# A change to a kernel

A Trainium2 kernel in raw Bass. Each change is traced through the code before it is run; then its result is given, and at the end why.

## The inputs

From the reference program:

~~~python
D_MODEL = 1024
BATCH = 1
SEQ = 128
DEPTH = 2
DEC_BATCH = 1
DEC_SEQ = 512
PAST_LEN = 128
GRID_W = 64
N_EVEN = (DEPTH + 1) // 2
N_ODD = DEPTH // 2
CHUNK = 128
Q_BLOCK = 128
EPS = 1e-6
RET_HEADS = 8
RET_DK = 64
RET_DV = 128
RET_Q = RET_HEADS * RET_DK
RET_V = RET_HEADS * RET_DV
SSM_D_INNER = 1024
SSM_HEADDIM = 64
SSM_HEADS = SSM_D_INNER // SSM_HEADDIM
SSM_GROUPS = 4
SSM_RATIO = SSM_HEADS // SSM_GROUPS
SSM_STATE = 128
SSM_XBC = SSM_D_INNER + 2 * SSM_GROUPS * SSM_STATE
HYB_IN = 2 * RET_Q + 2 * RET_V + SSM_D_INNER + SSM_XBC + SSM_HEADS
HYB_MIX = RET_V + SSM_D_INNER
ATT_HEADS = 16
ATT_KV_HEADS = 4
ATT_RATIO = ATT_HEADS // ATT_KV_HEADS
ATT_HD = 64
ATT_QKV = (ATT_HEADS + 2 * ATT_KV_HEADS) * ATT_HD
ROT_FREQS = ATT_HD // 4
ROPE_BASE = 10000.0
FFN_HIDDEN = 2816
kernel_name = 'hybrid_retention_ssd_gqa_prefix_dit_step'
~~~

The reference program's inputs, by name, type and shape:

~~~text
x_prompt: float32 [1, 128, 1024]
x_sample: float32 [1, 512, 1024]
state_ret: float32 [1, 1, 2, 8, 64, 128]
state_ssm: float32 [1, 1, 2, 16, 128, 64]
cache_attn_k: float32 [1, 1, 128, 4, 64]
cache_attn_v: float32 [1, 1, 128, 4, 64]
c: float32 [1, 1024]
c_ctx: float32 [1024]
w_mod: float32 [2, 1024, 6144]
b_mod: float32 [2, 6144]
norm_mix: float32 [2, 1024]
norm_ffn: float32 [2, 1024]
ffn_w_up: float32 [2, 1024, 5632]
ffn_conv_w: float32 [2, 3, 5632]
ffn_conv_b: float32 [2, 5632]
ffn_w_down: float32 [2, 2816, 1024]
hyb_w_in: float32 [1, 1024, 6160]
hyb_w_out: float32 [1, 2048, 1024]
ret_log_decay: float32 [1, 2, 8]
ret_gn_gain: float32 [1, 1024]
ssm_conv_w: float32 [1, 3, 2048]
ssm_conv_b: float32 [1, 2048]
ssm_a_log: float32 [1, 2, 16]
ssm_dt_bias: float32 [1, 2, 16]
ssm_d: float32 [1, 2, 16]
ssm_norm_gain: float32 [1, 1024]
attn_w_qkv: float32 [1, 1024, 1536]
attn_q_gain: float32 [1, 64]
attn_k_gain: float32 [1, 64]
attn_w_o: float32 [1, 1024, 1024]
~~~

## The kernel

This version passes the check below. Parts that the changes do not touch are left out, as marked.

~~~python
import concourse.bass as bass
from concourse import mybir
from contextlib import ExitStack
D_MODEL, SEQ, DEC, PAST = 1024, 128, 512, 128
KT = D_MODEL // 128
FFN = 2816
FT = FFN // 128
PARTS = [8, 7, 7]
FIRST = [0, 8, 15]
NCH = 5
TOK = 644
HALF = TOK // 2
COL = [0, 130, 258, 386, 514]
PROMPT, SAMPLE = (0, 128), (130, 642)
EMPTY = (128, 642)
RH, RDK, RDV = 8, 64, 128
SH, SG, SR, SN, SP_ = 16, 4, 4, 128, 64
AH, AG, AR, AD = 16, 4, 4, 64
# ... lines 19 to 21 left out
C_ID, C_TRIF, C_TRIB, C_NEGF, C_NEGB, C_IJF, C_IJB, C_ONES, C_ID2 = [128 * n for n in range(9)]
C_COMB = C_ID2 + 64
C_SIGN = C_COMB + 2
C_RPOS = C_SIGN + 1
C_EPS = C_RPOS + 4
C_ID32 = C_EPS + 1
C_ALL = C_ID32 + 32
# ... lines 29 to 59 left out
    both = np.stack([cos, sin], 0).reshape(2, 4, 128, 64)
    return np.ascontiguousarray(both.transpose(2, 0, 1, 3)).astype(np.float32)
def build(nc, a, o):
    F32, F32R = mybir.dt.float32, mybir.dt.float32r
    ACT, ALU, AX = mybir.ActivationFunctionType, mybir.AluOpType, mybir.AxisListType
    ds = bass.ds
    ADD, SUB, MUL, MAX, MIN = ALU.add, ALU.subtract, ALU.mult, ALU.max, ALU.min
    class Stage:
        pass
    stages, order = {}, []
# ... lines 70 to 72 left out
        s.u0 = sum(t.M for t in order)
        s.f0 = sum(t.M for t in order if t.fm)
        stages[name] = s
# ... lines 76 to 99 left out
    tp_base, tpf_base, n, full = {}, {}, 0, 0
# ... lines 101 to 103 left out
        tp_base[name], tpf_base[name] = n, full
# ... lines 105 to 107 left out
    with ctx:
        sems = {}
        def S(name):
            if name not in sems:
                sems[name] = ctx.enter_context(nc.semaphore(name))
            return sems[name]
        def sb(name, shape, dt=F32):
            return ctx.enter_context(nc.sbuf_tensor(name, shape, dt))
        cst = sb("cst", [128, C_ALL])
        ident = cst[:, C_ID:C_ID + 128]
        tri = [cst[:, C_TRIF:C_TRIF + 128], cst[:, C_TRIB:C_TRIB + 128]]
        ones = cst[:, C_ONES:C_ONES + 128]
        eps = cst[:, C_EPS:C_EPS + 1]
# ... lines 121 to 126 left out
        modrow_at = nc.sbuf_base
# ... lines 128 to 132 left out
        ssmgain, gngain = sb("ssmgain", [128, KT]), sb("gngain", [128, KT])
# ... lines 134 to 137 left out
        mv, rsd = sb("mv", [128, RH, NCH, 2]), sb("rsd", [128, RH, NCH])
        warm = sb("warm", [128, 1])
        ssq, rs = sb("ssq", [128, TOK]), sb("rs", [128, 2, NCH])
        hf2 = sb("hf2", [128, 2, TOK])
        u_sb = sb("u_sb", [128, 2, TOK])
        t_at = nc.sbuf_base
        t_sb = sb("t_sb", [128, 2, TOK])
        sq, tn = u_sb, t_sb
        dtp = sb("dtp", [128, 3])
        lrow, lpair = sb("lrow", [128, 16]), sb("lpair", [128, 2, 4])
        drow, dsum = sb("drow", [128, 2, SH]), sb("dsum", [128, SH])
        qkgain = sb("qkgain", [128, 2, 64])
        H_BYTES = 2 * KT * TOK * 4
        h_hi, h_lo = sb("h_hi", [128, KT, TOK], F32R), sb("h_lo", [128, KT, TOK], F32R)
        H0 = nc.sbuf_base - H_BYTES
        A0 = nc.sbuf_base
        arena = sb("arena", [128, (nc.sbuf_bytes_remaining - 64) // 4])
        A_BYTES = (arena.shape[1]) * 4
        class Region:
            def __init__(self, at, size):
                self.at, self.end = at, at + size
            def __call__(self, name, shape, dt=F32):
                n = 4
                for k in shape[1:]:
                    n *= k
                n = -(-n // 32) * 32
                assert self.at + n <= self.end, (name, self.at + n - self.end)
                t = nc.alloc_sbuf_tensor_at(name, shape, dt, offset=self.at)
                self.at += n
                return t
        A = Region(A0, A_BYTES)
        xsy = A("xsy", [128, KT, TOK])
        mark = A.at
# ... lines 171 to 195 left out
        A = Region(mark, A0 + A_BYTES - mark)
        qkT = A("qkT", [128, 8, TOK])
        kTM, vTM = A("kTM", [128, NCH, 512]), A("vTM", [128, NCH, 1024])
        gT = A("gT", [128, KT, TOK])
        sT2 = u_sb
        zs = hf2
        W = Region(mark + KT * TOK * 4, 28672)
        mrawB, maccB = W("mrawB", [128, 2, UNIT]), W("maccB", [128, 2, 2, 512])
# ... lines 204 to 219 stand in the diff
        vtok = A("vtok", [128, NCH, 256])
        vpast = A("vpast", [128, 256])
        mark = A.at
        PT = A("PT", [128, 2, NCH, AR, 128])
# ... lines 224 to 239 left out
        A = Region(A0, A_BYTES)
        hid_hi, hid_lo = A("hid_hi", [128, 8, TOK], F32R), A("hid_lo", [128, 8, TOK], F32R)
        ps = ctx.enter_context(nc.psum_tensor("ps", [128, 8, 512], F32))
        def pj(f):
            return ps[:, 2 * (f % 2):2 * (f % 2) + 2, 0:HALF]
        flat = ps[:, :, :].rearrange("p b c -> p (b c)")
        TP = flat[:, 2048:2048 + 640].rearrange("p (c t) -> p c t", c=NCH)
# ... lines 247 to 249 left out
        def tile(t, k):
            return t[:, ds(k, 1), :].rearrange("p a c -> p (a c)")
        def chunk(c):
            return slice(COL[c], COL[c] + 128)
# ... lines 254 to 269 left out
        MA = stages["modA"].M
# ... lines 271 to 293 left out
        def pe_tile(pe, s, r, k, i, f, X, low=None):
            for n, (w, v) in enumerate(((w_hi, X[0]), (w_lo, X[0]), (w_hi, X[1]))):
                if n == 2 and low:
                    pe.wait_ge(*low)
                for hh in range(2):
                    last = pe.matmul(pj(f)[:, hh, :], w[:, i % 2, k * 128:(k + 1) * 128], v[:, k, hh * HALF:(hh + 1) * HALF],
                                     start=(k == 0 and n == 0), stop=(k == s.K - 1 and n == 2))
            return last
        def pe_unit(pe, s, r, j, X, used=None):
            b, f = s.u0 + r, s.f0 + r
            pe.wait_ge(S("w_lo"), b + 1 - MA + 2 * j)
            if f >= 2 or not isinstance(j, int):
                pe.wait_ge(S(f"pj_read{f % 2}"), f // 2 + j)
            for k in range(s.K):
                last = pe_tile(pe, s, r, k, b, f, X)
                if used and k < s.K - 1:
                    last.then_inc(S(used), 1)
            last.then_inc(S("pe_unit"), 1)
# ... lines 312 to 315 left out
        def pe_begin(pe, s, r):
            b, f = s.u0 + r, s.f0 + r
            pe.wait_ge(S("w_lo"), b + 1 - MA)
            if f >= 2:
                pe.wait_ge(S(f"pj_read{f % 2}"), f // 2)
        def pe_first(pe, units, X, ready):
# ... lines 322 to 328 left out
            for n, k in steps:
# ... lines 330 to 332 left out
                low = None
                if n == 0:
                    low = (S(ready[0]), ready[1] + k + 1)
# ... lines 336 to 344 left out
        def tp_read(s, r):
            return S(f"pj_read{(s.f0 + r) % 2}")
        def all_read(eng, f):
            for q in range(2):
                if (f + 1 - q) // 2:
                    eng.wait_ge(S(f"pj_read{q}"), (f + 1 - q) // 2)
        def tp_free(pe, t):
            pe.wait_ge(S("tp_read"), t)
        def tp_full(eng, t):
            eng.wait_ge(S("tp_full"), t + 1)
        H, HID = (h_hi, h_lo), (hid_hi, hid_lo)
# ... lines 356 to 414 left out
        QA = 8
# ... lines 416 to 460 left out
        def pe_mod_sum(pe, q0, q1):
            pe.wait_ge(S("mod_part"), q1)
            n = 8 * (q1 - q0)
            for t in range(4):
                last = pe.matmul(B7[32 * t:32 * t + 32, COLS0:COLS0 + n].rearrange("p (q g b) -> p q g b", g=2, b=4),
                                 cst[:, C_ID32:C_ID32 + 32], part[:, q0:q1, :, t:16:4], start=True, stop=True)
            last.then_inc(S("mod_cols"), 1)
        def dve_mod(dve, name, cols):
            t0, t1, parts = PARTS_OF[name]
            n = {"modA": 0, "modB": 2, "modC": 3, "modD": 5}[name]
            dve.wait_ge(S("mod_cols"), cols)
            if n:
                src = B7[:, COLS0:COLS0 + 2 * (t1 - t0)].rearrange("p (q g b) -> p q b g", g=2, b=4)
                dve.tensor_tensor(ALL_MODS[:, t0:t1, :].rearrange("p (q b) g -> p q b g", b=4), src,
                                  ALL_BIAS[:, t0:t1].rearrange("p (q b) -> p q b", b=4).unsqueeze(3).to_broadcast([128, (t1 - t0) // 4, 4, 2]),
                                  ADD).then_inc(S("mod"), 1)
            else:
                src = B7[:, COLS0 + 2 * t0:COLS0 + 2 * t1].rearrange("p (m g) -> p m g", g=2)
                dve.tensor_tensor(ALL_MODS[:, t0:t1, :], src,
                                  ALL_BIAS[:, t0:t1].unsqueeze(2).to_broadcast([128, t1 - t0, 2]), ADD).then_inc(S("mod"), 1)
            dve.wait_ge(S("mod"), n + 1)
            for l, w in parts:
                part = modT[:, l, (3 * w + 1) * KT:(3 * w + 2) * KT, :]
                ins = dve.scalar_tensor_tensor(gains[:, l, w, :, :], part, 1.0,
                                               norms[:, l, w, :].unsqueeze(2).to_broadcast([128, KT, 2]), ADD, MUL)
            if parts:
                ins.then_inc(S("mod"), 1)
                dve.wait_ge(S("mod"), n + 2)
# ... lines 489 to 491 left out
        APPLIED = ["norm00", "normS", "retT", "norm01", "norm10", "norm11"]
        WIDE = [p for p in NORMS if p != "normS"]
# ... lines 494 to 565 left out
        def act_warm(act):
            act.activation(warm[:, :], eps, ACT.Sqrt)
# ... lines 568 to 574 left out
        GROUPS = ((PROMPT, 0), (SAMPLE, 128))
        def dve_apply(dve, name, src, scale, shift, hook=None):
            n0, wide = KT * APPLIED.index(name), name in WIDE
# ... lines 578 to 588 left out
            def low(k):
                dve.wait_ge(S("h_hi"), n0 + k + 1)
                for (c0, c1), at in GROUPS:
                    hi = h_hi[:, k, c0:c1].bitcast(F32)
                    if shift is None:
                        ins = dve.tensor_tensor(h_lo[:, k, c0:c1], tn[:, k % 2, c0:c1], hi, SUB)
                    else:
                        ins = dve.scalar_tensor_tensor(h_lo[:, k, c0:c1], tn[:, k % 2, c0:c1], shift(k, int(at > 0)), hi, ADD, SUB)
                ins.then_inc(S("h_ready"), 1)
# ... lines 598 to 608 left out
        def act_apply(act, name, scale=None, shift=None, hook=None, used=None):
# ... lines 610 to 625 left out
        def hready(name):
            return ("h_ready", KT * APPLIED.index(name))
        def act_conv_in(act, s, r, j, cw):
# ... lines 629 to 631 left out
            act.activation(two(u_sb[:, r % 2, :]), pj(s.f0 + r), ACT.Copy).then_inc(S("cv_u"), 1)
            act.activation(two(t_sb[:, r % 2, :]), pj(s.f0 + r), ACT.Identity, bias=cw[:, r + 4 * j, 3:4] if isinstance(j, int) else cw[:, ds(r + 4 * j, 1), 3],
                           scale=cw[:, r + 4 * j, 1:2] if isinstance(j, int) else cw[:, ds(r + 4 * j, 1), 1]).then_inc(tp_read(s, r), 1)
        def dve_conv(dve, s, r, j, cw):
# ... lines 636 to 638 left out
            dve.wait_ge(tp_read(s, r), f // 2 + 1 + 2 * j)
            dve.scalar_tensor_tensor(t_sb[:, p, 1:TOK], u_sb[:, p, 0:TOK - 1], w(0), t_sb[:, p, 1:TOK],
                                     MUL, ADD).then_inc(S("cv_mid"), 1)
            dve.wait_ge(S("cv_mid"), c + 1 + 4 * j)
            dve.scalar_tensor_tensor(t_sb[:, p, 0:TOK - 1], u_sb[:, p, 1:TOK], w(2), t_sb[:, p, 0:TOK - 1],
                                     MUL, ADD).then_inc(S("cv_done"), 1)
# ... lines 645 to 652 left out
        def pe_T(pe, name, i, src, ready):
# ... lines 654 to 657 left out
            last.then_inc(S("tp_full"), 1)
        def dve_T(dve, name, i, dst):
            tp_full(dve, tpf_base[name] + i)
            dve.tensor_copy(dst, TP).then_inc(S("tp_read"), 1)
        PIECES = [(0, 0, 0, 128, 0), (1, 0, 130, HALF, 130), (1, 1, 0, 320, HALF)]
        def dve_residual(dve, s, r, gate, first=False):
            evac_wait(dve, s, r, 0)
            out = pj(s.f0 + r)
            for g, hh, a0, a1, c0 in PIECES:
                xs_ = x[:, r, c0:c0 + a1 - a0]
                ins = dve.scalar_tensor_tensor(xs_, out[:, hh, a0:a1], gate(r, g), xs_, MUL, ADD)
# ... lines 669 to 679 stand in the diff
                    if r == s.M - 2:
# ... lines 681 to 691 stand in the diff
                if not norm or r < s.M - 1:
                    dve_split(dve, s.u0 + r + 2)
# ... lines 694 to 700 stand in the diff
                    hooks[r]()
                if norm and 0 < r < s.M - 1:
                    dve_add_square(dve, norm, r - 1)
        def pe_stage(pe, s, X, ready=None, hooks=None):
            if ready and s.name != "wo_ret":
                pe_first(pe, ((s, 0), (s, 1)), X, ready)
            elif ready:
                pe_first(pe, ((s, 0),), X, ready)
                pe_unit(pe, s, 1, 0, X)
            if hooks:
                for r in range(2 if ready else 0, s.M):
                    if r in hooks:
                        hooks[r]()
                    pe_unit(pe, s, r, 0, X)
                return
            with pe.Fori(1 if ready else 0, s.M // 2) as j:
                for r in range(2):
                    pe_unit(pe, s, r, j, X)
        def act_up(act, s, l):
            cw = fconv[:, l, 2 * FIRST[s.part]:2 * (FIRST[s.part] + PARTS[s.part]), :]
            def body(r, j):
# ... lines 722 to 725 left out
                if r % 2:
                    act.wait_ge(S("cv_done"), s.c0 + r + 4 * j)
                    act.activation(t_sb[:, 0, :], t_sb[:, 0, :], ACT.Silu).then_inc(S("hid_silu"), 1)
                    act.wait_ge(S("hid_mul"), p + 1 + 2 * j)
                    act.activation(tile(hid_hi, r // 2 + 2 * j), hf2[:, 0, :], ACT.Copy).then_inc(S("hid_hi"), 1)
            for_units(act, s, body)
        def dve_up(dve, s, l):
            cw = fconv[:, l, 2 * FIRST[s.part]:2 * (FIRST[s.part] + PARTS[s.part]), :]
            def body(r, j):
                dve_split(dve, s.u0 + r + 2, j)
                dve_conv(dve, s, r, j, cw)
                if r % 2:
                    p = s.p0 + r // 2
                    dve.wait_ge(S("hid_silu"), p + 1 + 2 * j)
                    dve.wait_ge(S("cv_done"), s.c0 + r + 1 + 4 * j)
# ... lines 741 to 764 left out
            dve.tensor_copy(ident_r[:, :], ident).then_inc(S("set"), 1)
            dve.tensor_copy(id2_r[:, :], cst[:, C_ID2:C_ID2 + 64]).then_inc(S("set"), 1)
            dve.tensor_scalar(nid2_r[:, :], cst[:, C_ID2:C_ID2 + 64], -1.0, None, MUL).then_inc(S("set"), 1)
            dve.tensor_copy(neg_r[:, :, :], cst[:, C_NEGF:C_NEGF + 256].rearrange("p (d c) -> p d c", d=2)).then_inc(S("set"), 1)
# ... lines 769 to 771 left out
            dve.tensor_tensor(dtp[:, 2:3], dtp[:, 1:2], cst[:, C_SIGN:C_SIGN + 1], MUL).then_inc(S("set"), 1)
            dve.tensor_tensor(dsum[:, :], drow[:, 0, :], drow[:, 1, :], ADD).then_inc(S("set"), 1)
# ... lines 774 to 1139 left out
        KV = [(0, 0), (1, 0), (0, 1), (0, 2), (0, 3), (1, 4), (1, 3), (1, 2)]
        def pe_ret_in(pe):
            qk, v, g_ = stages["qk"], stages["v"], stages["g"]
# ... lines 1143 to 1169 left out
        def act_ret_in(act):
            for name in ("qk", "v", "g"):
                s = stages[name]
                if name == "v":
                    act.wait_ge(S("sq_add"), SQ0["normS"] + KT)
                for r in range(7 if name == "g" else 8):
# ... lines 1176 to 1180 left out
                    elif name == "v":
                        if r >= 2:
                            act.wait_ge(S("tp_full"), tpf_base["v"] + r - 1)
# ... lines 1184 to 1186 left out
                    ins.then_inc(tp_read(s, r), 1)
                    if name == "qk" and r == 2:
                        act_root(act, "normS")
        def act_last_g(act):
# ... lines 1191 to 1193 left out
            act.activation(two(gT[:, 7, :]), pj(s.f0 + 7), ACT.Silu).then_inc(tp_read(s, 7), 1)
        def dve_ret_in(dve):
            for n, name in enumerate(("qk", "v", "g")):
                s = stages[name]
                for r in range(7 if name == "g" else 8):
# ... lines 1199 to 1202 left out
                    elif 4 <= i < 12:
                        dve_T(dve, "v", i - 4, vTM[:, :, (i - 4) * 128:(i - 3) * 128])
                    if name == "qk" and r == 2:
                        dve_rstd(dve, "normS")
                    if n + r == 0:
                        dve.wait_ge(S("st_ssm0"), 32)
# ... lines 1209 to 1356 stand in the diff
        def pool_tables(pool):
            pool.wait_ge(S("ld_small"), 16 * N_SMALL)
            pool.wait_ge(S("ld_rope"), 16)
            gq, gk = qkgain[:, 0, :], qkgain[:, 1, :]
            pool.tensor_scalar(gq, gq, AD ** -0.5, 1.0, MUL, MUL).then_inc(S("tab"), 1)
# ... lines 1362 to 1373 left out
        def pool_rope(pool):
            pool.wait_ge(S("tab"), 2)
            for m, i in enumerate(CHAIN):
                tab = tabk if i < 2 else tabq
                pool.wait_ge(S("tp_read"), tp_base["qkv"] + i + 1)
# ... lines 1379 to 1390 left out
                pool.tensor_tensor(rt1[:, :, :], rt1[:, :, :], rt2[:, :, :], ADD).then_inc(S("roped"), 1)
# ... lines 1392 to 1502 left out
                    dve.tensor_copy(vtok[:, :, (i - 10) * 128:(i - 9) * 128], TP).then_inc(S("tp_read"), 1)
# ... lines 1504 to 1593 left out
        def act_att(act):
            t0, f0 = tp_base["att"], tpf_base["att"]
# ... lines 1596 to 1601 left out
            def put(n):
                g, c, r = place(n)
                u, nb = n // AR, blocks(c)[1] - blocks(c)[0]
# ... lines 1605 to 1635 left out
        def dve_att(dve):
            t0, f0 = tp_base["att"], tpf_base["att"]
# ... lines 1638 to 1644 left out
            def put(n):
                g, c, r = place(n)
                u, nb = n // AR, blocks(c)[1] - blocks(c)[0]
# ... lines 1648 to 1650 left out
                dve.tensor_copy(PT[:, u % 2, 0:nb, r, :], TP[:, 0:nb, :]).then_inc(S("tp_read"), 1)
# ... lines 1652 to 1669 left out
            dve.tensor_copy(vtok[:, :, 128:256], TP).then_inc(S("tp_read"), 1)
# ... lines 1671 to 1685 left out
        def pool_att(pool):
            for u in range(N_ATT // AR):
# ... lines 1688 to 1691 left out
                pool.tensor_tensor(dg[:, u % 2, :, :], ident.unsqueeze(1).to_broadcast([128, AR, 128]),
                                   prs[:, at:at + AR].unsqueeze(2).to_broadcast([128, AR, 128]), MUL).then_inc(S("at_d"), 1)
        def gate(l, part):
            return lambda k, g: modcol(l, part, k, g)
# ... lines 1696 to 1700 left out
        def _(sp):
# ... lines 1702 to 1707 left out
            for u in range(MA):
# ... lines 1709 to 1711 left out
                if u == 4:
                    sp.dma_start(cst[:, :], a["consts"]).then_inc(S("ld_cst"), 16)
# ... lines 1714 to 1717 left out
            for s in order[1:]:
                if s.name == "xs":
                    for r in range(8):
                        sp_unit(sp, s, r, 0)
                        if r == 1:
# ... lines 1723 to 1735 stand in the diff
                            i += 1
                        late = s.u0 + r - 4
# ... lines 1738 to 1744 stand in the diff
                    continue
                if s.name == "kk":
                    sp_mod(sp, m)
                    assert m == 79
                    sp.wait_ge(S("mod_part"), 20)
                    sp.wait_ge(S("h_ready"), KT * (APPLIED.index("retT") + 1))
# ... lines 1751 to 1766 left out
            for r in range(KT):
                sp.wait_ge(tp_read(s, r), (s.f0 + r) // 2 + 1)
# ... lines 1769 to 1771 left out
        def _(act):
# ... lines 1773 to 1778 left out
            act_ssd(act)
            act_z(act)
            act.wait_ge(S("st_ssm0"), 32)
# ... lines 1782 to 1796 stand in the diff
                act_up(act, stages[f"up0{n}"], 0)
                act_out_stage(act, stages[f"dn0{n}"], "norm10" if n == 2 else None)
            act_root(act, "norm10")
            act_apply(act, "norm10", gain(1, 0), gate(1, 0), lambda: act_split(act, stages["dn02"].u0 + 9))
# ... lines 1801 to 1811 left out
        def _(dve):
# ... lines 1813 to 1823 left out
            dve_ssd(dve)
            dve_z(dve)
            dve_ret_in(dve)
# ... lines 1827 to 1837 stand in the diff
                dve_up(dve, stages[f"up0{n}"], 0)
                dve_out_stage(dve, stages[f"dn0{n}"], gate(0, 5), "norm10" if n == 2 else None, None,
                              {6: lambda: dve_mod(dve, "modD", MA // 4 + 3)} if n == 2 else {})
# ... lines 1841 to 1847 left out
            for n in range(3):
                dve_up(dve, stages[f"up1{n}"], 1)
                dve_out_stage(dve, stages[f"dn1{n}"], gate(1, 5))
        @block.gpsimd
# ... lines 1852 to 1857 stand in the diff
        @block.tensor
        def _(pe):
            pe_modA(pe)
            pe_ssd_in(pe)
            pe_ssd(pe)
            pe_z(pe)
# ... lines 1864 to 1871 stand in the diff
                s = stages[f"up0{n}"]
                pe_stage(pe, s, H, hready("norm01") if n == 0 else None)
                pe_stage(pe, stages[f"dn0{n}"], HID, ("hid_ready", s.p0),
                         {6: lambda: pe_mod_sum(pe, 8, 20)} if n == 2 else None)
# ... lines 1876 to 1901 left out
def kernel(x_prompt, x_sample, state_ret, state_ssm, cache_attn_k, cache_attn_v, c, c_ctx,
# ... lines 1903 to 1909 left out
    A = {}
    xf = np.zeros((128, KT, TOK), f32)
    xf[:, :, PROMPT[0]:PROMPT[1]] = _feat(x_prompt[0]).transpose(0, 2, 1)
    xf[:, :, SAMPLE[0]:SAMPLE[1]] = _feat(x_sample[0]).transpose(0, 2, 1)
    A["x"] = xf
# ... lines 1915 to 1920 stand in the diff
    A["norms"] = _feat(np.stack([norm_mix, norm_ffn], 1))
    w = hyb_w_in[0]
    dt = np.zeros((D_MODEL, 128), f32)
    for at in range(0, 128, 32):
# ... lines 1925 to 1937 left out
    for at in range(0, 128, 64):
# ... lines 1939 to 1957 left out
    ins, arrays = {}, {}
# ... lines 1959 to 1961 left out
        ins[name] = nc.dram_tensor(f"in_{name}", v.shape, f, kind="ExternalInput").ap()
# ... lines 1963 to 1967 left out
    s_ret = r["out_s_ret"].reshape(2, 64, 2, 4, 128).transpose(2, 3, 0, 1, 4).reshape(1, 1, 2, RH, RDK, RDV)
# ... lines 1969 to 1972 left out
~~~

## The check

Each version is built for the chip and then run in the instruction-level simulator with its race detector on. The run must end, and the outputs must be finite and agree with the reference within bounds. A version can fail by a data race, a semaphore race, a deadlock, NaN or inf, wrong values, a read of memory that it has not written, or a refusal by the build. The simulator fills memory that was never written with NaN and refuses most reads of bytes that still belong to an earlier tile. The race detector takes semaphore waits and drains, with what follows from them, as order. Queue order serves between TensorE's matmuls and transposes, except in the row-tile case below; on another engine it does not order a compute instruction's write after an earlier compute instruction's read, whatever the distance. It also counts as data races, when nothing orders them, two engines on one PSUM bank and 32-partition quadrant, reads included; two matmuls from different row tiles of one tiling mode into one bank and quadrant; and two Pool instructions in which different Q7 cores both read or both write the same 16 partitions, the cores being counted from each operand's start partition. A wait on an engine's compute instruction covers its earlier compute instructions. Most reads of SBUF or PSUM bytes last written under another tensor's name are refused, padding included.

## Change 1, to the kernel above

~~~diff
--- before.py
+++ after.py
@@ -204,16 +204,22 @@
         flipB = W("flipB", [128, UNIT])
         flipA = nc.alloc_sbuf_tensor_at("flipA", [128, UNIT], F32, offset=t_at)
         part = Region(A0 + A_BYTES - 2560, 2560)("part", [128, 20, 2, 16])
-        yret = Region(A0, mark - A0)("yret", [128, NCH, 1024])
-        B = Region(H0, H_BYTES)
-        mTf, mTb = B("mTf", [128, RH, 128]), B("mTb", [128, RH, 128])
-        PTr = B("PTr", [128, 2, NCH, 128])
+        B = Region(A0, mark - A0)
+        mTf = B("mTf", [128, RH, 128])
+        mTb = nc.alloc_sbuf_tensor_at("mTb", [128, RH, 128], F32, offset=B.at)
+        yv = B("yv", [128, 2, 2, NCH, 128])
         kw = B("kw", [128, 2, NCH, 128])
-        Sr = B("Sr", [128, 4, 2, 128])
-        s0r, soutr = B("s0r", [128, 4, 2, 128]), B("soutr", [128, 2, 4, 128])
-        rdec = B("rdec", [128, 4, 16])
-        rtot = B("rtot", [128, 2, 4])
-        bst = B("bst", [128, RH, NCH, 6])
+        rdec, rtot = B("rdec", [128, 4, 16]), B("rtot", [128, 2, 4])
+        bst, nb = B("bst", [128, 2, NCH, 6]), B("nb", [128, RH, NCH])
+        PTr = nc.alloc_sbuf_tensor_at("PTr", [128, 2, NCH, 128], F32, offset=H0 + 6 * TOK * 4)
+        Sr = nc.alloc_sbuf_tensor_at("Sr", [128, 3, 2, 128], F32, offset=H0 + (KT + 6) * TOK * 4)
+        soutr = nc.alloc_sbuf_tensor_at("soutr", [128, 2, 4, 128], F32, offset=modrow_at)
+        def over(t):
+            return t[:, :, :].rearrange("p a c -> p (a c)")[:, 0:1024]
+        Dq = over(u_sb).rearrange("p (n d t) -> p n d t", n=4, d=2)
+        qd = over(t_sb).rearrange("p (d c t) -> p d c t", d=2, c=4)
+        s0r = over(hf2).rearrange("p (n d v) -> p n d v", n=4, d=2)
+        pos = cst[:, C_NEGF:C_NEGF + 256].rearrange("p (d t) -> p d t", d=2)
         A = Region(A0, A_BYTES)
         Q2 = A("Q2", [128, AH, TOK - 4], F32R)
         K2h, K2l = A("K2h", [128, AG, 6, 128], F32R), A("K2l", [128, AG, 6, 128], F32R)
@@ -669,11 +675,13 @@
                 if first and g and not hh:
                     ins.then_inc(S("res_a"), 1)
             ins.then_inc(tp_read(s, r), 1)
-        def act_out_stage(act, s, norm=None):
+        def act_out_stage(act, s, norm=None, hooks={}):
             for r in range(s.M):
                 evac_wait(act, s, r, 0)
                 if not norm or r < s.M - 1:
                     act_split(act, s.u0 + r + 2)
+                if r in hooks:
+                    hooks[r]()
                 if norm:
                     f = s.f0 + r
                     act_square(act, norm, r, x[:, r, :], (tp_read(s, r), f // 2 + 1), (S("res_a"), WIDE.index(norm) if r == s.M - 1 else 0))
@@ -681,11 +689,12 @@
                         act_warm(act)
         LATE = [("wo_ret", r) for r in range(7)]
         for n, k in enumerate((8, 8, 5)):
-            LATE += [(f"up0{n}", r) for r in range(1, 2 * PARTS[n], 2)] + [(f"dn0{n}", r) for r in range(k)]
-        assert len(LATE) == 82 - 4 * QA
+            LATE += [(f"up0{n}", r) for r in range(2 * PARTS[n]) if r % 2 or (n == 1 and r in (4, 10))] + [(f"dn0{n}", r) for r in range(k)]
+        EARLY = 28
+        assert len(LATE) == 80 - EARLY
         def dve_late(dve, s, r):
             if (s.name, r) in LATE:
-                dve_mod_unit(dve, 4 * QA - 2 + LATE.index((s.name, r)))
+                dve_mod_unit(dve, EARLY + LATE.index((s.name, r)))
         def dve_out_stage(dve, s, gate, norm=None, units=None, hooks={}):
             all_read(dve, s.f0)
             for r in range(s.M):
@@ -694,7 +703,7 @@
                 else:
                     dve_add_square(dve, norm, r - 1)
                 dve_residual(dve, s, r, gate, norm and r == s.M - 1)
-                if units is not None:
+                if units is not None and units + r < EARLY:
                     dve_mod_unit(dve, units + r)
                 dve_late(dve, s, r)
                 if r in hooks:
@@ -1209,148 +1218,245 @@
                         dve.wait_ge(S("st_ssm1"), 32)
                     if 8 * n + r < 22:
                         dve_mod_unit(dve, 8 * n + r)
-        def act_ret_setup(act):
-            act.wait_ge(S("pe_unit"), stages["wo_ssm"].u0 + 8)
-            for d, (m, at) in enumerate(((mTf, C_IJF), (mTb, C_IJB))):
-                for h in range(RH):
-                    last = act.activation(m[:, h, :], cst[:, at:at + 128], ACT.Exp, scale=lrow[:, d * 8 + h:d * 8 + h + 1])
+        R = (flat[:, 1024:1664].rearrange("p (c t) -> p c t", c=NCH), flat[:, 0:640].rearrange("p (c t) -> p c t", c=NCH))
+        KVR = flat[:, 3072:4096].rearrange("p (n v) -> p n v", n=8)
+        def act_decay_masks(act, d):
+            if d == 0:
+                act.wait_ge(S("h_ready"), KT * (APPLIED.index("normS") + 1))
+            for h in range(RH):
+                last = act.activation((mTf, mTb)[d][:, h, :], cst[:, (C_IJF, C_IJB)[d]:(C_IJF, C_IJB)[d] + 128], ACT.Exp,
+                                      scale=lrow[:, d * 8 + h:d * 8 + h + 1])
             last.then_inc(S("ret_set"), 1)
+        def act_decay_rows(act):
             for n in range(4):
-                last = act.activation(rdec[:, n, :], lrow[:, :], ACT.Exp, scale=cst[:, C_RPOS + n:C_RPOS + n + 1])
-            act.activation(rtot[:, :, :], lpair[:, :, :], ACT.Exp, scale=128.0).then_inc(S("ret_set"), 1)
-        def dve_ret_setup(dve):
-            dve.wait_ge(S("ret_set"), 1)
+                act.activation(rdec[:, n, :], lrow[:, :], ACT.Exp, scale=cst[:, C_RPOS + n:C_RPOS + n + 1])
+            act.activation(rtot[:, :, :], lpair[:, :, :], ACT.Exp, scale=128.0)
+            act.wait_ge(S("ld_pos"), 16)
+            for p in range(4):
+                for d in range(2):
+                    last = act.activation(Dq[:, p, d, :], pos[:, d, :], ACT.Exp, scale=lpair[:, d, p:p + 1])
+            last.then_inc(S("ret_set"), 1)
+        def act_state_load(act):
+            act.wait_ge(S("mod_part"), 6)
+            act.dma_start(s0r, a["s_ret"]).then_inc(S("ld_s0r"), 16)
+        def act_kw(act, p):
+            act.wait_ge(S("ret_set"), 3)
+            if p:
+                act.wait_ge(S("ret_kv"), p)
+            else:
+                act.wait_ge(S("tp_read"), tp_base["v"] + 8)
+            for d in range(2):
+                for e in range(2):
+                    h = 2 * p + e
+                    last = act.activation(kw[:, d, :, 64 * e:64 * e + 64], kTM[:, :, 64 * h:64 * h + 64], ACT.Copy,
+                                          scale=rdec[:, 2 + d, h + 8 * d:h + 8 * d + 1])
+            last.then_inc(S("ret_kw"), 1)
+        def dve_decay_masks(dve):
+            dve.wait_ge(S("ret_set"), 2)
             for d, m in enumerate((mTf, mTb)):
                 dve.tensor_tensor(m[:, :, :], m[:, :, :], tri[d].unsqueeze(1).to_broadcast([128, RH, 128]),
                                   MUL).then_inc(S("ret_m"), 1)
             dve.wait_ge(S("ret_m"), 2)
             dve.tensor_tensor(mTf[:, :, :], mTf[:, :, :], mTb[:, :, :], ADD).then_inc(S("ret_m"), 1)
-        def pe_ret(pe):
-            all_read(pe, stages["wo_ssm"].f0 + 8)
-            pe.wait_ge(S("tp_read"), tp_base["normS"] + 1)
+        def pool_ret(pool):
+            pool.wait_ge(S("mod_part"), 7)
             for p in range(4):
                 if p:
-                    pe.wait_ge(S("ret_rd"), 4 * p)
+                    pool.wait_ge(S("ret_y"), 2 * p)
                 else:
-                    pe.wait_ge(S("mod"), 3)
+                    pool.wait_ge(S("ret_set"), 3)
+                pool.tensor_tensor(qd, qkT[:, p:p + 1, 130:642].rearrange("p a (c t) -> p a c t", c=4).to_broadcast([128, 2, 4, 128]),
+                                   Dq[:, p, :, :].unsqueeze(2).to_broadcast([128, 2, 4, 128]), MUL).then_inc(S("ret_q"), 1)
+        def pe_ret_scores(pe, p, heads):
+            for c in range(NCH):
+                for e in heads:
+                    rows = slice(64 * e, 64 * e + 64)
+                    last = pe.matmul(R[e][:, c, :], tile(qkT, 4 + p)[rows, chunk(c)], tile(qkT, p)[rows, chunk(c)],
+                                     start=True, stop=True)
+                    if c == NCH - 1:
+                        last.then_inc(S("ret_s"), 1)
+        def pe_ret_states(pe, p):
+            pe.wait_ge(S("ret_kw"), p + 1)
+            if p:
+                pe.wait_ge(S("ret_rec"), 6 * p)
+                pe.wait_ge(S("ret_so"), p)
+            for n, (d, c) in enumerate(KV):
                 for e in range(2):
-                    rows = slice(64 * e, 64 * e + 64)
-                    out = flat[:, 1024 * e:1024 * e + 640].rearrange("p (c t) -> p c t", c=NCH)
-                    for c in range(NCH):
-                        last = pe.matmul(out[:, c, :], tile(qkT, 4 + p)[rows, chunk(c)], tile(qkT, p)[rows, chunk(c)],
-                                         start=True, stop=True)
-                    last.then_inc(S("ret_s"), 1)
-                pe.wait_ge(S("ret_kw"), 4 * p + 4)
-                for n, (d, c) in enumerate(KV):
-                    for e in range(2):
-                        last = pe.matmul(flat[64 * e:64 * e + 64, 2048 + n * 128:2048 + (n + 1) * 128],
-                                         kw[:, d, c, 64 * e:64 * e + 64], vTM[:, c, ds(p * 256 + 128 * e, 128)],
-                                         start=True, stop=True)
-                last.then_inc(S("ret_kv"), 1)
+                    h = 2 * p + e
+                    last = pe.matmul(KVR[64 * e:64 * e + 64, n, :], kw[:, d, c, 64 * e:64 * e + 64], vTM[:, c, 128 * h:128 * h + 128],
+                                     start=True, stop=True)
+            last.then_inc(S("ret_kv"), 1)
+        def pe_ret_turn(pe, h):
+            pe.wait_ge(S("ret_nrm"), h + 1)
+            tp_free(pe, tp_base["retT"] + h)
+            for c in range(NCH):
+                last = pe.transpose(TP[:, c, :], yv[:, h // 2 % 2, h % 2, c, :], ident)
+            last.then_inc(S("tp_full"), 1)
+        def pe_ret_out(pe, p):
+            for c in range(NCH):
                 for e in range(2):
-                    rows = slice(64 * e, 64 * e + 64)
-                    pe.wait_ge(S("ret_pt"), 2 * p + e + 1)
-                    out = flat[:, 1024 * e:1024 * e + 640].rearrange("p (c t) -> p c t", c=NCH)
-                    for c in range(NCH):
-                        last = pe.matmul(out[:, c, :], PTr[:, e, c, :], vTM[:, c, ds(p * 256 + 128 * e, 128)],
-                                         start=True, stop=True)
-                    last.then_inc(S("ret_y"), 1)
-                    if e == 0:
-                        pe.wait_ge(S("ret_rec"), 8 * p + 8)
-                    else:
-                        pe.wait_ge(S("ret_rd"), 4 * p + 2)
-                    for c in range(1, NCH):
-                        last = pe.matmul(flat[:, 3072 + (c - 1) * 256:3072 + c * 256], tile(qkT, p)[rows, chunk(c)],
-                                         Sr[rows, c - 1, :, :].rearrange("p d v -> p (d v)"), start=True, stop=True)
-                    last.then_inc(S("ret_i"), 1)
-        def act_ret(act):
-            act.wait_ge(S("tp_read"), tp_base["v"] + 8)
-            act.wait_ge(S("ret_set"), 2)
-            act.wait_ge(S("h_ready"), KT * (APPLIED.index("normS") + 1))
-            with act.Fori(0, 4) as p:
+                    h = 2 * p + e
+                    if c == 0:
+                        pe.wait_ge(S("ret_pt"), h + 1)
+                    last = pe.matmul(R[e][:, c, :], PTr[:, e, c, :], vTM[:, c, 128 * h:128 * h + 128], start=True, stop=(c == 0))
+                if c == 0:
+                    pe.wait_ge(S("ret_rec"), 6 * p + 6)
+                    pe.wait_ge(S("ret_q"), p + 1)
+                    pe.wait_ge(S("ld_s0r"), 16)
+                    continue
                 for d in range(2):
                     for e in range(2):
-                        act.activation(kw[:, d, :, 64 * e:64 * e + 64], kTM[:, :, ds(p * 128 + 64 * e, 64)], ACT.Copy,
-                                       scale=rdec[:, 2 + d, ds(2 * p + e + 8 * d, 1)]).then_inc(S("ret_kw"), 1)
+                        rows = slice(64 * e, 64 * e + 64)
+                        k = c - 2 if d == 0 else 3 - c
+                        state = s0r[rows, p, d, :] if k < 0 else Sr[rows, k, d, :]
+                        last = pe.matmul(R[e][:, c, :], qd[rows, d, c - 1, :], state, start=False, stop=(d == 1))
+                        if d and c == NCH - 1:
+                            last.then_inc(S("ret_y"), 1)
+                if p and c in (2, 3):
+                    pe_ret_turn(pe, 2 * p - 4 + c)
+        def pe_ret(pe):
+            f = stages["wo_ssm"].f0 + 6
+            assert f % 2 == 1
+            pe.wait_ge(S("tp_read"), tp_base["normS"] + 1)
+            pe.wait_ge(S("pj_read1"), f // 2 + 1)
+            pe_ret_scores(pe, 0, (0,))
+            pe.wait_ge(S("mod"), 3)
+            pe_ret_states(pe, 0)
+            pe.wait_ge(S("pj_read0"), (f + 1) // 2 + 1)
+            pe_ret_scores(pe, 0, (1,))
+            for p in range(4):
+                pe_ret_out(pe, p)
+                if p < 3:
+                    pe_ret_states(pe, p + 1)
+                    pe.wait_ge(S("ret_yc"), 2 * p + 2)
+                    pe_ret_scores(pe, p + 1, (0, 1))
+        def pe_wo_ret(pe):
+            s = stages["wo_ret"]
+            n0 = hready("retT")[1]
+            for k in range(KT):
+                if k in (4, 5):
+                    pe_ret_turn(pe, 2 + k)
+                for n in range(2):
+                    if k == 0:
+                        pe.wait_ge(S("ret_yc"), 7 + n)
+                        pe_begin(pe, s, n)
+                    pe.wait_ge(S("h_hi"), n0 + k + 1)
+                    last = pe_tile(pe, s, n, k, s.u0 + n, s.f0 + n, H, (S("h_ready"), n0 + k + 1))
+                    if k == KT - 1:
+                        last.then_inc(S("pe_unit"), 1)
+            for r in range(2, KT):
+                if r == 6:
+                    pe_mod_sum(pe, 2, 8)
+                pe_unit(pe, s, r, 0, H)
+        def act_ret(act):
+            def states(p):
+                act.wait_ge(S("ret_kv"), p + 1)
+                if p == 0:
+                    act.wait_ge(S("mod_part"), 7)
+                act.activation(soutr[:, :, p, :], KVR[:, 0:2, :], ACT.Copy).then_inc(S("ret_so"), 1)
+                if p < 3:
+                    act_kw(act, p + 1)
+            def outputs(p):
                 for e in range(2):
-                    act.wait_ge(S("ret_y"), 2 * p + e + 1)
-                    act.activation(yret[:, :, ds(p * 256 + e * 128, 128)],
-                                   flat[:, 1024 * e:1024 * e + 640].rearrange("p (c t) -> p c t", c=NCH),
-                                   ACT.Copy).then_inc(S("ret_yc"), 1)
+                    h = 2 * p + e
+                    act.wait_ge(S("ret_y"), h + 1)
+                    if p >= 2:
+                        act.wait_ge(S("tp_full"), tpf_base["retT"] + h - 3)
+                    act.activation(yv[:, p % 2, e, :, :], R[e], ACT.Copy).then_inc(S("ret_yc"), 1)
+            def high(h):
+                act.wait_ge(S("tp_read"), tp_base["retT"] + h + 1)
+                act.activation(h_hi[:, h, :], gT[:, h, :], ACT.Copy).then_inc(S("h_hi"), 1)
+            def norm(p):
+                act.wait_ge(S("ret_ag"), p + 1)
+                act.activation(rsd[:, 2 * p:2 * p + 2, :], mv[:, 2 * p:2 * p + 2, :, 1], ACT.Sqrt, bias=eps).then_inc(S("ret_sq"), 1)
+                act.wait_ge(S("ret_nb"), p + 1)
+                for e in range(2):
+                    h = 2 * p + e
+                    for c in range(NCH):
+                        y = yv[:, p % 2, e, c, :]
+                        last = act.activation(y, y, ACT.Identity, bias=nb[:, h, c:c + 1], scale=rsd[:, h, c:c + 1])
+                    last.then_inc(S("ret_nrm"), 1)
+            act_warm(act)
+            states(0)
+            for p in range(4):
+                outputs(p)
+                if p:
+                    high(2 * p - 2)
+                    high(2 * p - 1)
+                if p < 3:
+                    states(p + 1)
+                else:
+                    act.wait_ge(S("ret_so"), 4)
+                    act.dma_start(o["s_ret"], soutr[:, :, :, :]).then_inc(S("st_ret"), 16)
+                norm(p)
+            high(6)
+            high(7)
         def dve_ret(dve):
+            n0 = KT * APPLIED.index("retT")
+            def recur(p):
+                dve.wait_ge(S("ret_kv"), p + 1)
+                for k in range(3):
+                    for d in range(2):
+                        if k:
+                            dve.wait_ge(S("ret_rec"), 6 * p + 2 * (k - 1) + d + 1)
+                        prev = Sr[:, k - 1, d, :] if k else s0r[:, p, d, :]
+                        dve.scalar_tensor_tensor(Sr[:, k, d, :], prev, rtot[:, d, p:p + 1], KVR[:, 2 + 3 * d + k, :],
+                                                 MUL, ADD).then_inc(S("ret_rec"), 1)
+            def mask(p, e):
+                dve.wait_ge(S("ret_s"), 2 * p + e + 1)
+                dve.tensor_tensor(PTr[:, e, :, :], R[e], mTf[:, 2 * p + e:2 * p + e + 1, :].to_broadcast([128, NCH, 128]),
+                                  MUL).then_inc(S("ret_pt"), 1)
+            def stats(p):
+                for e in range(2):
+                    dve.wait_ge(S("ret_yc"), 2 * p + e + 1)
+                    for c in range(NCH):
+                        ins = dve.bn_stats(bst[:, e, c, :], yv[:, p % 2, e, c, :])
+                    ins.then_inc(S("ret_bn"), 1)
+                for e in range(2):
+                    dve.wait_ge(S("ret_bn"), 2 * p + e + 1)
+                    for c in range(NCH):
+                        ins = dve.bn_aggr(mv[:, 2 * p + e, c, :], bst[:, e, c, :])
+                ins.then_inc(S("ret_ag"), 1)
+            def scales(p):
+                hs = slice(2 * p, 2 * p + 2)
+                dve.wait_ge(S("ret_sq"), p + 1)
+                dve.reciprocal(rsd[:, hs, :], rsd[:, hs, :]).then_inc(S("ret_rc"), 1)
+                dve.wait_ge(S("ret_rc"), p + 1)
+                dve.scalar_tensor_tensor(nb[:, hs, :], mv[:, hs, :, 0], -1.0, rsd[:, hs, :], MUL, MUL).then_inc(S("ret_nb"), 1)
+            def gates(h):
+                tp_full(dve, tpf_base["retT"] + h)
+                for (c0, c1), at in GROUPS:
+                    g_ = gT[:, h, c0:c1]
+                    ins = dve.scalar_tensor_tensor(g_, flat[:, 2048 + at:2048 + at + c1 - c0], gngain[:, h:h + 1], g_, MUL, MUL)
+                ins.then_inc(S("tp_read"), 1)
+            def low(h):
+                dve.wait_ge(S("h_hi"), n0 + h + 1)
+                dve.tensor_tensor(h_lo[:, h, :], gT[:, h, :], h_hi[:, h, :].bitcast(F32), SUB).then_inc(S("h_ready"), 1)
             dve.wait_ge(S("ret_m"), 3)
             dve.wait_ge(S("ld_s0r"), 16)
-            with dve.Fori(0, 4) as p:
-                for e in range(2):
-                    dve.wait_ge(S("ret_s"), 2 * p + e + 1)
-                    dve.tensor_tensor(PTr[:, e, :, :], flat[:, 1024 * e:1024 * e + 640].rearrange("p (c t) -> p c t", c=NCH),
-                                      mTf[:, ds(2 * p + e, 1), :].to_broadcast([128, NCH, 128]), MUL).then_inc(S("ret_pt"), 1)
-                dve.wait_ge(S("ret_kv"), p + 1)
-                kv = flat[:, 2048:3072].rearrange("p (n v) -> p n v", n=8)
-                dve.tensor_copy(soutr[:, :, ds(p, 1), :].rearrange("p d a v -> p d (a v)"), kv[:, 0:2, :]).then_inc(S("ret_so"), 1)
-                for d in range(2):
-                    dve.tensor_copy(Sr[:, 3 * d, d, :], s0r[:, ds(p, 1), d, :].rearrange("p a v -> p (a v)")).then_inc(S("ret_rec"), 1)
-                for k in range(3):
-                    for d in range(2):
-                        dst = k + 1 if d == 0 else 2 - k
-                        dve.wait_ge(S("ret_rec"), 8 * p + 2 * k + d + 1)
-                        ins = dve.scalar_tensor_tensor(Sr[:, dst, d, :], Sr[:, dst - 1 if d == 0 else dst + 1, d, :],
-                                                       rtot[:, d, ds(p, 1)], kv[:, 2 + 3 * d + k, :], MUL, ADD)
-                        ins.then_inc(S("ret_rec"), 1)
-                for e in range(2):
-                    yh = yret[:, 1:5, ds(p * 256 + e * 128, 128)]
-                    dve.wait_ge(S("ret_yc"), 2 * p + e + 1)
-                    dve.wait_ge(S("ret_i"), 2 * p + e + 1)
-                    it = flat[:, 3072:4096].rearrange("p (c d v) -> p d c v", c=4, d=2)
-                    for d in range(2):
-                        if d:
-                            dve.wait_ge(S("ret_rd"), 4 * p + 2 * e + 1)
-                        dve.scalar_tensor_tensor(yh, it[:, d, :, :], rdec[:, d, ds(2 * p + e + 8 * d, 1)], yh,
-                                                 MUL, ADD).then_inc(S("ret_rd"), 1)
-                    dve.wait_ge(S("ret_rd"), 4 * p + 2 * e + 2)
-                    for c in range(NCH):
-                        ins = dve.bn_stats(bst[:, ds(2 * p + e, 1), c, :].rearrange("p a b -> p (a b)"),
-                                           yret[:, c, ds(p * 256 + e * 128, 128)])
-                    ins.then_inc(S("ret_bn"), 1)
-            dve.wait_ge(S("ret_bn"), RH)
-            for h in range(RH):
-                for c in range(NCH):
-                    ins = dve.bn_aggr(mv[:, h, c, :], bst[:, h, c, :])
-            ins.then_inc(S("ret_ag"), 1)
-        def act_ret_out(act):
-            act.wait_ge(S("ret_ag"), 1)
-            act.activation(rsd[:, :, :], mv[:, :, :, 1], ACT.Sqrt, bias=eps).then_inc(S("ret_sq"), 1)
-            n0 = KT * APPLIED.index("retT")
-            for k in range(KT):
-                act.wait_ge(S("tp_read"), tp_base["retT"] + k + 1)
-                act.activation(h_hi[:, k, :], gT[:, k, :], ACT.Copy).then_inc(S("h_hi"), 1)
-        def dve_ret_out(dve):
-            dve.wait_ge(S("ret_sq"), 1)
-            dve.reciprocal(rsd[:, :, :], rsd[:, :, :]).then_inc(S("ret_rc"), 1)
-            dve.wait_ge(S("ret_rc"), 1)
-            n0 = KT * APPLIED.index("retT")
-            for k in range(KT + 2):
-                if k < KT:
-                    for c in range(NCH):
-                        yc = yret[:, c, k * 128:(k + 1) * 128]
-                        ins = dve.tensor_scalar(yc, yc, mv[:, k, c, 0:1], rsd[:, k, c:c + 1], SUB, MUL)
-                    ins.then_inc(S("ret_nrm"), 1)
-                if 1 <= k <= KT:
-                    tp_full(dve, tpf_base["retT"] + k - 1)
-                    for (c0, c1), at in GROUPS:
-                        g_ = gT[:, k - 1, c0:c1]
-                        ins = dve.scalar_tensor_tensor(g_, flat[:, 2048 + at:2048 + at + c1 - c0], gngain[:, k - 1:k], g_, MUL, MUL)
-                    ins.then_inc(S("tp_read"), 1)
-                if k >= 2:
-                    dve.wait_ge(S("h_hi"), n0 + k - 1)
-                    dve.tensor_tensor(h_lo[:, k - 2, :], gT[:, k - 2, :], h_hi[:, k - 2, :].bitcast(F32), SUB).then_inc(S("h_ready"), 1)
-        def pe_ret_out(pe):
-            for k in range(KT):
-                pe.wait_ge(S("ret_nrm"), k + 1)
-                tp_free(pe, tp_base["retT"] + k)
-                for c in range(NCH):
-                    last = pe.transpose(TP[:, c, :], yret[:, c, k * 128:(k + 1) * 128], ident)
-                last.then_inc(S("tp_full"), 1)
+            mask(0, 0)
+            recur(0)
+            mask(0, 1)
+            for p in range(4):
+                if p:
+                    gates(2 * p - 2)
+                    gates(2 * p - 1)
+                stats(p)
+                if p < 3:
+                    recur(p + 1)
+                    mask(p + 1, 0)
+                    mask(p + 1, 1)
+                elif p:
+                    low(2 * p - 2)
+                scales(p)
+                if p:
+                    if p < 3:
+                        low(2 * p - 2)
+                    low(2 * p - 1)
+            for h in (6, 7):
+                gates(h)
+            for h in (6, 7):
+                low(h)
         QKV = [("kk", 0), ("kk", 1)] + [("q", r) for r in range(8)] + [("vv", 0), ("vv", 1)]
         CHAIN = list(range(10))
         TQ = flat[:, 3072:3072 + 640].rearrange("p (c t) -> p c t", c=NCH)
@@ -1723,13 +1829,16 @@
                             for t, src in small:
                                 sp.dma_start(t, src).then_inc(S("ld_small"), 16)
                     continue
+                if s.name == "z":
+                    sp.wait_ge(S("set"), 4)
+                    sp.dma_start(cst[:, C_NEGF:C_NEGF + 256], a["pos"]).then_inc(S("ld_pos"), 16)
                 if s.name == "bc":
                     sp.dma_start(s0[:, :, :, :], a["s_ssm"]).then_inc(S("ld_s0"), 16)
                 if s.name in ("z", "qk", "v", "g", "wo_ssm", "wo_ret") or s.name[:3] in ("up0", "dn0"):
                     for r in range(s.M):
                         sp_unit(sp, s, r, 0)
                         b = s.u0 + r - stages["qk"].u0
-                        if b - (3 if i < 22 else 5) == i and i < 4 * QA:
+                        if b - (3 if i < 22 else 5 if i < EARLY else 7) == i and i < 4 * QA:
                             if i == 0:
                                 sp.wait_ge(S("ssd_t"), SH)
                             sp_half(sp, i)
@@ -1738,7 +1847,7 @@
                         if late == stages["wo_ret"].u0:
                             sp.wait_ge(S("ret_y"), RH)
                             sp.wait_ge(S("ret_kv"), 4)
-                        for t, rt in LATE[2:]:
+                        for t, rt in LATE[4 * QA - EARLY:]:
                             if stages[t].u0 + rt == late:
                                 sp_mod(sp, m)
                                 m += 1
@@ -1782,15 +1891,12 @@
             act.wait_ge(S("st_ssm1"), 32)
             act_ret_in(act)
             act_apply(act, "normS", hook=lambda: act_last_g(act), used="h_used")
-            act_out_stage(act, stages["wo_ssm"])
-            act_ret_setup(act)
-            act.dma_start(s0r[:, :, :, :], a["s_ret"]).then_inc(S("ld_s0r"), 16)
+            act_out_stage(act, stages["wo_ssm"], None,
+                          {1: lambda: act_decay_masks(act, 0), 2: lambda: act_decay_masks(act, 1), 3: lambda: act_decay_rows(act),
+                           4: lambda: act_state_load(act), 5: lambda: act_kw(act, 0)})
             act_ret(act)
-            act.wait_ge(S("ret_so"), 4)
-            act.dma_start(o["s_ret"], soutr[:, :, :, :]).then_inc(S("st_ret"), 16)
+            act_out_stage(act, stages["wo_ret"], "norm01")
             act.wait_ge(S("st_ret"), 16)
-            act_ret_out(act)
-            act_out_stage(act, stages["wo_ret"], "norm01")
             act_root(act, "norm01")
             act_apply(act, "norm01", gain(0, 1), gate(0, 3), lambda: act_split(act, stages["wo_ret"].u0 + 9))
             for n in range(3):
@@ -1827,11 +1933,9 @@
             dve_mod(dve, "modB", MA // 4 + 1)
             dve.wait_ge(S("mod_part"), 5)
             dve_apply(dve, "normS", xsy, lambda k, g: ssmgain[:, k:k + 1], None, lambda: dve_split(dve, stages["g"].u0 + 9))
-            dve_out_stage(dve, stages["wo_ssm"], gate(0, 2), None, 22)
-            dve_ret_setup(dve)
+            dve_out_stage(dve, stages["wo_ssm"], gate(0, 2), None, 22, {6: lambda: dve_decay_masks(dve)})
             dve_ret(dve)
-            dve_ret_out(dve)
-            dve_out_stage(dve, stages["wo_ret"], gate(0, 2), "norm01", None, {4: lambda: dve_mod(dve, "modC", MA // 4 + 2)})
+            dve_out_stage(dve, stages["wo_ret"], gate(0, 2), "norm01", None, {6: lambda: dve_mod(dve, "modC", MA // 4 + 2)})
             dve_rstd(dve, "norm01")
             dve_apply(dve, "norm01", x, gain(0, 1), gate(0, 3), lambda: dve_split(dve, stages["wo_ret"].u0 + 9))
             for n in range(3):
@@ -1852,6 +1956,7 @@
         def _(pool):
             pool.wait_ge(S("csil"), 1)
             pool_ssd(pool)
+            pool_ret(pool)
             pool_tables(pool)
             pool_rope(pool)
             pool_att(pool)
@@ -1864,8 +1969,7 @@
             pe_ret_in(pe)
             pe_stage(pe, stages["wo_ssm"], H, hready("normS"))
             pe_ret(pe)
-            pe_ret_out(pe)
-            pe_stage(pe, stages["wo_ret"], H, hready("retT"), {4: lambda: pe_mod_sum(pe, 2, 8)})
+            pe_wo_ret(pe)
             pe_wide(pe, "norm01")
             pe_spread(pe, "norm01")
             for n in range(3):
@@ -1915,6 +2019,7 @@
     A["cond"] = np.ascontiguousarray(_feat(np.stack([c_ctx, c[0]])).transpose(0, 2, 1))
     A["consts"] = constants()
     A["rope"] = rope_tables()
+    A["pos"] = np.tile(np.concatenate([np.arange(1, 129), np.arange(128, 0, -1)])[None], (128, 1))
     A["w_modA"] = _mod_units(w_mod[0][:, :2 * D_MODEL])
     A["w_modB"] = _mod_units(np.concatenate([w_mod[0][:, 2 * D_MODEL:], w_mod[1]], 1))
     A["b_mod"] = _feat(b_mod)
~~~

### Trace

1. Hunks in order.
- Layout: mTf, yv (mTb aliased at its start), kw, rdec, rtot, bst, nb go over xsy. PTr and Sr go over h_hi/h_lo planes 6 and up, soutr at modrow_at, Dq/qd/s0r over u_sb/t_sb/hf2, and pos over C_NEGF.
- act_out_stage gains hooks. LATE gains (up01, 4) and (up01, 10), and EARLY = 28.
- dve_out_stage caps the units at EARLY.
- The retention block is rewritten on ACT, DVE, Pool and PE. R[0] is flat 1024:1664 (banks 2, 3), R[1] is flat 0:640 (banks 0, 1), KVR is flat 3072:4096 (banks 6, 7), and TP is banks 4, 5.
- SP: load of pos, new mod lags, LATE slice.
- ACT, DVE, Pool and PE main bodies: hooks, order, st_ret wait moved later, pe_wo_ret.
- Host: array pos.

2. Space in B. The limit is mark - A0 = 8*644*4 = 20608 if no omitted line moves mark. mTf 4096, yv 2*2*5*128*4 = 10240, kw 5120, rdec 256, rtot 32, bst 240 padded to 256, nb 160: total 20160. It fits by 448 bytes. PTr runs from 15456 to 20576 in h_hi, inside 20608. Sr has 3072 bytes in h_lo planes 6 and 7 (5152 bytes). Both fit.

3. Do the new tensors over xsy collide with normS? `act.wait_ge(S("h_ready"), KT * (APPLIED.index("normS") + 1))` precedes the first mask write. The DVE increments of h_ready follow its wait on h_hi, so both engines' normS work is covered. All the other B writes come after it through ret_set.

4. mTb against yv. The last read of mTb is the DVE add that raises ret_m to 3. mask(0,0) follows `dve.wait_ge(S("ret_m"), 3)`, PE waits for ret_pt, and ACT waits for ret_y before writing yv. The alias is ordered.

5. LATE count: wo_ret 7, odd up units 8+7+7 = 22 plus 2, dn 8+8+5 = 21. The sum is 52 = 80 - 28, so the assert holds. SP loads unit 27 at b = 32 and unit 28 at b = 35. Unit 28 is consumed at wo_ret r = 0 (b = 32), a lag of 3, as for unit 22 (b = 27, consumed at b = 24). LATE[4:] holds 48 entries. (dn02, 4) would need dn02 r = 8, which does not exist, so 47 are issued. If m begins at 32, it stands at 79. The body of dve_up that calls dve_late on even r is left out.

6. PSUM entry to pe_ret. f = wo_ssm.f0 + 6 is odd, so r = 6 uses banks 2, 3. `pj_read1 >= f // 2 + 1` frees these for R[0], and `pj_read0 >= (f + 1) // 2 + 1` frees banks 0, 1 for R[1]. Scores for e = 0 and e = 1 come from different row tiles but land in different banks.

7. Accumulation in pe_ret_out. For each c, R[e][:, c] gets one start=True matmul, then two start=False ones. The next c starts only afterwards, so clearing the bank's bits hurts no open group. Head 0 uses full or 0:64 rows and head 1 full or 64:128, in separate banks, so two row tiles of one mode never share a bank. State index for d = 0: c = 1 gives k = -1 (s0r), c = 4 gives k = 2. For d = 1: c = 4 gives -1, c = 1 gives 2. Sr has 3 slots. The indices are right.

8. Progress. First trip: ret_s 1, ret_kv 1, ret_s 2 feed mask(0,0), recur(0), mask(0,1). Middle trip, p = 1: turns 0 and 1 wait for ret_nrm 1 and 2, raised by norm(0) before outputs(1). Turn 1 waits for gates(0), which DVE reaches after mask(1,1). Last trip, p = 3: turns 4 and 5; outputs waits for tp_full up to base + 4, turn 3, issued at p = 2. Turns 6 and 7 sit at k = 4, 5 of pe_wo_ret and need only norm(3). low(4) needs high(4), which ACT runs after outputs(3). No cycle appears.

9. KVR readers. Formerly one engine, DVE, read all of it: the soutr tensor_copy and the recurrence. Now ACT has `act.activation(soutr[:, :, p, :], KVR[:, 0:2, :], ACT.Copy)`, and DVE has `KVR[:, 2 + 3 * d + k, :]`. Which banks? n = 0..3 are flat 3072:3584, bank 6; n = 4..7 are bank 7. ACT reads n = 0, 1 in bank 6. DVE at k = 0, d = 0 reads n = 2, and at k = 1, d = 0 reads n = 3, also bank 6. Both span all 128 partitions, so all four quadrants are shared.

10. Does anything order those reads? ACT states(0) waits for `ret_kv >= 1` and mod_part 7. DVE recur(0) waits for `ret_kv >= 1` and, before it, ret_m, ld_s0r and ret_s 1. DVE never waits for ret_so; only PE and ACT itself do. ACT does not wait for ret_rec before the copy; only PE does. An indirect path for p = 0 would have to pass through PE's wait for ret_so or through something ACT does after the copy: PE first waits for ret_so in pe_ret_states(1), kw(1) and outputs(0) both come later, and DVE needs none of these for recur(0). In the other direction, the copy needs no result of recur(0): mod_part 7 was reached in wo_ssm. The two reads start off the same semaphore.

11. A later trip, p = 1. ACT runs states(1) after outputs(0). DVE runs recur(1) after stats(0), which needs ret_yc 2, raised before the states(1) copy. Both then wait for ret_kv 2, and neither follows the other. All four trips have the gap. The Trainium skill's PSUM page says two engines on one bank and quadrant collide, read against read at disjoint columns included, and ScalarE with VectorE is a named pair.

12. Remaining places. PTr is rewritten by mask(p+1) after ret_s, which follows PE's out matmuls. kw(p+1) waits for ret_kv p + 1. qd is rewritten after ret_y 2p. soutr over modrow_at is stored while the DVE mod units resume, and `act.wait_ge(S("st_ret"), 16)` now comes after wo_ret. Whether units 28 to 31 touch those bytes is decided by omitted lines. pos overwrites NEGF after `set` 4; the omitted readers of cst there cannot be checked.

13. Weighing. Sizes, indices and waits for progress hold where printed. The ACT copy of KVR[:, 0:2] beside DVE's reads of KVR[:, 2] and KVR[:, 3] in bank 6 is unordered on every trip, first met at p = 0 right after ret_kv reaches 1. The soutr question over modrow_at is only possible and comes later. The forecast is a data race by PSUM bank conflict between ScalarE and VectorE.

Verdict before the run: it fails with a data race (chance of passing: 6 in 100).

### Result

The version failed with a data race.

~~~text
PsumBankConflict: PSUM bank conflict (core 0): Activation READ(ps) and the earlier DVE READ(ps) both use PSUM bank 6, partitions 0-31, and nothing orders them: the earlier instruction is DVE instruction #503 and engine Activation is only synchronized with DVE instructions through #494.
Prior Instruction I-4951 : DVE TensorScalarPtr wait:S[ret_kv]>=1 out=[dt.float32@Sr_89_set:[[768, 128], [1, 128]]] in=[dt.float32@hf2_set:[[1288, 128], [1, 128]], dt.float32@rtot_85_set:[[8, 128], [1, 1]], dt.float32@ps_set+3328:[[4096, 128], [1, 128]]] op0=AluOpType.mult reverse0=False op1=AluOpType.add reverse1=False apply_transpose=False is_tensor_scalar_addr=False is_scalar_tensor_tensor=True is_tensor_tensor_scan=False negate_second_output=False  update:S[ret_rec]++1
Current Instruction I-1798 : ACT Activation wait:S[mod_part]>=7 out=[dt.float32@soutr_90_set:[[1024, 128], [512, 2], [1, 128]]] in=[dt.float32@ps_set+3072:[[4096, 128], [1, 256]], 0, 1, 0] func=ActivationFunctionType.Copy  update:S[ret_so]++1
~~~

## Trying a fix

Steps 9 to 11 found it. I-4951 is DVE's `recur` reading ps_set+3328, that is `KVR[:, 2, :]`; I-1798 is ACT's `soutr` copy from ps_set+3072. Both use bank 6, and ACT covers DVE only through #494, not #503. The copy must follow DVE's last `KVR` read on every trip.

~~~diff
--- before.py
+++ after.py
@@ -1354,4 +1354,5 @@
                 if p == 0:
                     act.wait_ge(S("mod_part"), 7)
+                act.wait_ge(S("ret_rec"), 6 * p + 6)
                 act.activation(soutr[:, :, p, :], KVR[:, 0:2, :], ACT.Copy).then_inc(S("ret_so"), 1)
                 if p < 3:
~~~

Each `recur(p)` raises `ret_rec` six times, so `6 * p + 6` puts the copy after all its `KVR` reads. No cycle results: `recur(p)` for p > 0 needs `ret_yc` 2p, raised before `states(p)`, and `recur(0)` needs only earlier work. PE still waits for `ret_rec` and `ret_so` before refilling `KVR`. The open risk is a hidden second fault, chiefly `soutr` at `modrow_at` while its store runs, which rests on left-out lines. Chance of passing: 70 in 100.

The patched version passed the check.

The run confirms the added wait; the patched version was not run on a chip. It cures the fault but over-orders. "must follow DVE's last `KVR` read" is false: `6 * p + 3` covers the reads in bank 6, and a DVE wait on `ret_so` would also serve. Given up is the copy's overlap with the bank 7 reads; `act_kw(p + 1)` is held too, and could precede the copy.

## Why change 1 failed

The rule is the message's and the Trainium skill's PSUM page's: two engines may not access one bank and quadrant at once, reads included. A shared producer's semaphore orders neither reader against the other. Before the change these products lay at flat 2048:3072 and DVE alone read them.

On a chip, harm comes when the reads overlap: the page measured ScalarE-read with VectorE-read raising `PSUM_COLLISION` and returning mostly wrong data.

The trace in hindsight. The trace's forecast was right. Steps 9 and 10 decided it. Step 11's later trips follow from the code, but the failing run reported only the first.

Step 8 is false where it says turns 6 and 7 "need only norm(3)": `pe_ret_turn` also calls `tp_free(pe, tp_base["retT"] + h)`, so turn 6 needs gates(5) and turn 7 needs gates(6). gates(5) waits for no turn after 5, and gates(6) waits for turn 6, which PE issues before turn 7, so the absence of a cycle stands. Step 7 is false for chunk 0: `continue` leaves it with its one start=True, stop=True matmul, and only chunks 1 to 4 get the two start=False ones. Its conclusion on the bits is unaffected. Step 10's "only PE does" leaves out DVE: `recur` itself waits for `ret_rec` when k > 0; this gives ACT no order, so the finding stands. Step 3 is false where it puts all the other `B` writes behind `ret_set`: ACT writes `mTb`, `rdec` and `rtot` without waiting for it, after its `h_ready` wait in program order; the conclusion stands.

Step 5's start of m at 32, and step 12 on pos and soutr, rested on left-out lines. The patched version keeps the pos load, ACT's write of soutr at `modrow_at` and the later `st_ret` wait, and it passed, so for the check these doubts close.

To carry over. When a change leaves two engines accessing one PSUM region, convert both engines' slices to banks and 32-partition quadrants. Where they share a bank and a quadrant, find waits or drains that order one access after the other, even if both only read and their columns are disjoint.
